# A change to a kernel

A Trainium2 kernel in Tile for eight cores. Each change is traced through the code before it is run; then its result is given, and at the end why.

## The inputs

From the reference program:

~~~python
D_MODEL = 1024
BATCH = 1
SEQ = 2048
DEPTH = 2
DEC_BATCH = 1
DEC_SEQ = 256
PAST_LEN = 128
N_MIXERS = 2
N_ATTN_LAYERS = (DEPTH + 1) // 2
N_MLSTM_LAYERS = DEPTH // 2
ATTN_HEADS = 16
ATTN_KV_HEADS = 4
ATTN_GROUP = ATTN_HEADS // ATTN_KV_HEADS
ATTN_HEAD_DIM = D_MODEL // ATTN_HEADS
ATTN_WIDTH = ATTN_HEADS * ATTN_HEAD_DIM
ATTN_KV_WIDTH = ATTN_KV_HEADS * ATTN_HEAD_DIM
ATTN_IN = 2 * ATTN_WIDTH + 2 * ATTN_KV_WIDTH
WINDOW = 128
BLOCK = 128
ROPE_THETA = 10000.0
MLSTM_HEADS = 4
MLSTM_V_DIM = D_MODEL // MLSTM_HEADS
MLSTM_QK_DIM = MLSTM_V_DIM // 2
MLSTM_WIDTH = MLSTM_HEADS * MLSTM_V_DIM
MLSTM_QK_WIDTH = MLSTM_HEADS * MLSTM_QK_DIM
MLSTM_N_GATES = 4 * MLSTM_HEADS
MLSTM_IN = 2 * MLSTM_QK_WIDTH + 3 * MLSTM_WIDTH + MLSTM_N_GATES
CHUNK = 64
EPS = 1e-6
NEG_INIT = -1e30
kernel_name = 'hybrid_swa_mlstm_bidir_encoder'
_drawn_inputs = setup_float32
def setup_float32(seed: int = 0) -> dict:
    key = jax.random.key(0)
    ks = jax.random.split(key, 14)
    f32 = jnp.float32
    x_prompt = jax.random.normal(ks[0], (BATCH, SEQ, D_MODEL), f32)
    x_sample = jax.random.normal(ks[1], (DEC_BATCH, DEC_SEQ, D_MODEL), f32)
    norm_g = 1.0 + 0.02 * jax.random.normal(ks[2], (DEPTH, D_MODEL), f32)
    attn_w_in = jax.random.normal(ks[3], (N_ATTN_LAYERS, D_MODEL, ATTN_IN), f32) * D_MODEL ** -0.5
    attn_sink = 0.5 * jax.random.normal(ks[4], (N_ATTN_LAYERS, ATTN_HEADS), f32)
    attn_w_out = jax.random.normal(ks[5], (N_ATTN_LAYERS, ATTN_WIDTH, D_MODEL), f32) * ATTN_WIDTH ** -0.5
    mlstm_w_in = jax.random.normal(ks[6], (N_MLSTM_LAYERS, D_MODEL, MLSTM_IN), f32) * D_MODEL ** -0.5
    ig_bias = 0.1 * jax.random.normal(ks[7], (N_MLSTM_LAYERS, 2, MLSTM_HEADS), f32)
    fg_bias = jnp.linspace(3.0, 6.0, MLSTM_HEADS, dtype=f32)[None, None, :] + 0.1 * jax.random.normal(ks[8], (N_MLSTM_LAYERS, 2, MLSTM_HEADS), f32)
    mlstm_gate_bias = jnp.stack([ig_bias[:, 0], fg_bias[:, 0], ig_bias[:, 1], fg_bias[:, 1]], axis=1).reshape(N_MLSTM_LAYERS, MLSTM_N_GATES)
    mlstm_head_norm = 1.0 + 0.02 * jax.random.normal(ks[9], (N_MLSTM_LAYERS, MLSTM_WIDTH), f32)
    mlstm_w_out = jax.random.normal(ks[10], (N_MLSTM_LAYERS, MLSTM_WIDTH, D_MODEL), f32) * MLSTM_WIDTH ** -0.5
    final_norm_g = 1.0 + 0.02 * jax.random.normal(ks[11], (D_MODEL,), f32)
    return {'x_prompt': x_prompt, 'x_sample': x_sample, 'norm_g': norm_g,
            'attn_w_in': attn_w_in, 'attn_sink': attn_sink, 'attn_w_out': attn_w_out,
            'mlstm_w_in': mlstm_w_in, 'mlstm_gate_bias': mlstm_gate_bias,
            'mlstm_head_norm': mlstm_head_norm, 'mlstm_w_out': mlstm_w_out,
            'final_norm_g': final_norm_g}
def setup_float32(seed=0):
    import zlib
    import numpy as np
    out = dict(_drawn_inputs(seed))
    spreads = {}
    factors = {'norm_g': 2.82, 'attn_sink': 64.0, 'mlstm_head_norm': 25.545, 'final_norm_g': 7.992}
    for name, (base, spread) in spreads.items():
        noise = np.random.default_rng([zlib.crc32(name.encode()), seed]).standard_normal(out[name].shape)
        drawn = base * np.exp(spread * noise) if base else spread * noise
        out[name] = __import__('jax').numpy.asarray(drawn.astype(out[name].dtype))
    for name, factor in factors.items():
        out[name] = (out[name] * factor).astype(out[name].dtype)
    return out
def setup_inputs():
    return {k: jnp.asarray(v).astype(jnp.bfloat16) for k, v in setup_float32(0).items()}
~~~

## The kernel

This version passes the check below. Parts that the changes do not touch are left out, as marked.

~~~python
import math
import numpy as np
import ml_dtypes
import concourse.bass as bass
import concourse.tile as tile
from concourse import mybir
from concourse.replica_groups import get_cc_xor_peer_info
F32 = mybir.dt.float32
BF = mybir.dt.bfloat16
H = mybir.dt.float16
ALU = mybir.AluOpType
AF = mybir.ActivationFunctionType
# ... lines 13 to 18 left out
def _tables():
# ... lines 20 to 41 left out
    ident = np.eye(128, dtype=np.float32)
# ... lines 43 to 45 left out
    selu = np.zeros((128, 8, 128), np.float32)
# ... lines 47 to 50 left out
    tri = np.triu(np.ones((128, 128), np.float32))
    cbf = np.concatenate([ident, swap, selu.reshape(128, 1024), tri, tri.T], axis=1)
# ... lines 53 to 60 left out
    return mask.astype(bf), rope, cbf.astype(bf), cf, pc
def kernel(tc, ins, outs):
    nc = tc.nc
    P = 128
    mask_d, rope_d, cbf_d, cf_d, pc_d = [nc.inline_tensor(t, name=n) for t, n in zip(_tables(), ["mk", "rp", "cb", "cf", "pc"])]
# ... lines 66 to 73 left out
    with es:
        cpool = es.enter_context(tc.sbuf_pool(name="const", bufs=1))
        wpool = es.enter_context(tc.sbuf_pool(name="wts", bufs=1))
        apool = es.enter_context(tc.sbuf_pool(name="acts", bufs=1))
        tmp = es.enter_context(tc.sbuf_pool(name="tmp", bufs=2))
        ps = es.enter_context(tc.psum_pool(name="ps", bufs=2))
        esA = contextlib.ExitStack()
        ta = esA.enter_context(tc.sbuf_pool(name="tmpA", bufs=2))
        pa = esA.enter_context(tc.sbuf_pool(name="attn", bufs=1))
        pid_s = nc.sync.partition_id()
        pid_a = nc.partition_id([mybir.EngineType.SP, mybir.EngineType.Activation])
        zw = cpool.tile([P, P], H, name="zw")
        nc.gpsimd.memset(zw[:], 0.0)
        epsc = cpool.tile([P, 1], F32, name="epsc")
        nc.gpsimd.memset(epsc[:], EPS)
        xt = [None] * 3
        xt[1] = pa.tile([P, 1024], BF, name="xt1")[:]
        xt[2] = pa.tile([P, 1024], BF, name="xt2")[:]
        xso = pa.tile([32, 1024], BF, name="xso")
        xpb = xp.rearrange("(b p) d -> b p d", p=P)
        xs32 = xs.rearrange("(b p) d -> b p d", p=32)
        def dynload(dst, view, idx, eng):
            eng.dma_start(dst, view[bass.ds(idx, 1), :, :].rearrange("a p d -> (a p) d"))
        def rep_load(dst, src_row, n, eng):
            eng.dma_start(dst, src_row.broadcast_to([P, n]))
        cbf = cpool.tile([P, 256 + 1024 + 256], BF, name="cbf")
        identh = cpool.tile([P, P], H, name="identh")
        grep = cpool.tile([P, 3, 1024], BF, name="grep")
        wq = wpool.tile([P, 8, 1024], BF, name="wq", tag="S1")
        wz = wpool.tile([P, 8, 1024], BF, name="wz", tag="S3")
        wkv = pa.tile([P, 8, 512], BF, name="wkv")
        wiv = wi_d.rearrange("(k p) c -> p k c", p=P)
        ropet = pa.tile([P, 2, 288], F32, name="ropet")
        maskt = pa.tile([P, 1024], BF, name="maskt")
        identf = cpool.tile([P, 128], F32, name="identf")
        pc = cpool.tile([P, 274], F32, name="pc")
        sinkb = cpool.tile([P, 20], BF, name="sinkb")
        gbias = cpool.tile([P, 1], BF, name="gbias")
        nc.gpsimd.memset(gbias[:], 0.0)
        hnb = cpool.tile([P, 8], BF, name="hnb")
        mi = wpool.tile([P, 8, 2064], BF, name="mi", tag="S0")
        miv = mi_d.rearrange("(k p) c -> p k c", p=P)
        ropev = rope_d[bass.ds(pid_s, 1), :, :, :].rearrange("o p a b -> (o p) a b")
        q = nc.sync
        dynload(xt[1], xpb, pid_s * 2, q)
        rep_load(grep[:, 0, :], ins["norm_g"][0:1, :], 1024, nc.scalar)
# ... lines 120 to 130 stand in the diff
        q.dma_start(wq[:, :, 512:1024], wiv[:, :, 512:1024])
        q.dma_start(wz[:, :, 0:512], wiv[:, :, 1536:2048])
        q.dma_start(maskt[:], mask_d[bass.ds(pid_s, 1), :, :].rearrange("o p a -> (o p) a"))
# ... lines 134 to 141 stand in the diff
        nc.gpsimd.memset(mhalf[:], -0.5)
        sum4 = cpool.tile([P, 32], H, name="sum4")
        nsink = cpool.tile([P, 20], F32, name="nsink")
        psink = cpool.tile([P, 20], F32, name="psink")
        gbf = cpool.tile([P, 1], F32, name="gbf")
        hn4 = cpool.tile([P, 8], F32, name="hn4")
        wg = cpool.tile([P, 8, P], BF, name="wg")
        nc.gpsimd.memset(wg[:], 0.0)
        def sink_prep():
            nc.vector.tensor_copy(psink[:, 0:16].rearrange("p (g h j) -> p g h j", g=4, h=2), sinkb[:, 0:16].rearrange("p (g j h) -> p g h j", g=4, h=2))
            for b in range(4):
                nc.vector.tensor_copy(psink[32 * b:32 * b + 32, 16:20].unsqueeze(2), psink[32 * b:32 * b + 32, 0:16].rearrange("p (g b) -> p g b", b=4)[:, :, b:b + 1])
            nc.vector.tensor_scalar(nsink[:], psink[:], -1.0, None, ALU.mult)
        def late_prep():
            nc.vector.tensor_tensor(sum4[:], identh[:, 0:32], identh[:, 32:64], ALU.add)
            nc.vector.tensor_tensor(sum4[:], sum4[:], identh[:, 64:96], ALU.add)
            nc.vector.tensor_tensor(sum4[:], sum4[:], identh[:, 96:128], ALU.add)
# ... lines 159 to 161 left out
            nc.vector.tensor_scalar(hn4[:], hnb[:], 0.25, None, ALU.mult)
        def powr(dst, src, n):
            w = dst.shape[-1]
            nc.gpsimd.tensor_scalar(dst, src, EPS, None, ALU.add)
            nc.gpsimd.tensor_tensor(dst, dst, mhalf[0:n, 0:w], ALU.pow)
        rot_n = [0]
        def psum(shape, dt, tag):
            if not isinstance(tag, str):
                rot_n[0] += 1
                tag = tag[rot_n[0] % len(tag)]
            return ps.tile(shape, dt, name=tag, tag=tag)
        def rsq(dst, src, n):
            nc.scalar.activation(dst, src, AF.Sqrt, bias=epsc[0:n, 0:1])
            nc.vector.reciprocal(dst, dst)
        def norm_scale(x_ap, n, gi, mode):
            sq = tmp.tile([P, 1024], BF, name="sq", tag="sq")
            ss = tmp.tile([P, 1], F32, name="ss", tag="ss", bufs=4)
            rs = tmp.tile([P, 1], F32, name="rs", tag="rs", bufs=4)
            if mode == "dve":
                nc.vector.tensor_tensor_reduce(sq[0:n], x_ap, x_ap, 1.0 / 1024, 0.0, ALU.mult, ALU.add, ss[0:n])
            else:
                nc.scalar.activation(sq[0:n], x_ap, AF.Square, scale=1.0 / 32, accum_out=ss[0:n])
            if mode == "pool":
# ... lines 185 to 191 stand in the diff
            xn = norm_scale(x_ap, n, gi, mode)
# ... lines 193 to 207 stand in the diff
        kso = pa.tile([P, 4, 32], H, name="kso")
        kds = pa.tile([P, 8, 128], H, name="kds")
        vso = pa.tile([32, 256], H, name="vso")
        vsr = pa.tile([32, 8, 256], H, name="vsr")
        vts = pa.tile([P, 2, 256], H, name="vts")
        def rope_apply(dst, raw, rot):
            t1 = ta.tile([P, 288], F32, name="t1", tag="t1")
            t2 = ta.tile([P, 288], F32, name="t2", tag="t2")
            nc.vector.tensor_tensor(t1[:], rot[:], ropet[:, 1, :], ALU.mult)
            nc.vector.tensor_tensor(t2[:], raw[:], ropet[:, 0, :], ALU.mult)
            nc.vector.tensor_tensor(dst, t1[:], t2[:], ALU.add)
# ... lines 219 to 221 left out
        def proj_rope(w_ap_of_k, dst):
            acc = psum([P, 288], F32, ("acc", "s"))
            proj_fm(w_ap_of_k, xn_o, 0, 288, acc[:])
            raw = ta.tile([P, 288], H, name="qraw", tag="qraw")
            nc.scalar.copy(raw[:], acc[:])
            rot = psum([P, 288], F32, "o")
            nc.tensor.matmul(rot[:], swap, raw[:], start=True, stop=True)
            rope_apply(dst, raw, rot)
        with tc.collective(replica_groups=GROUPS, shared_outs=[kv[:, 0, :], kv[:, 3, :], kds[:], vsr[:]], sems=3) as cc:
            for p in range(2):
                proj_rope(lambda k: wkv[:, k, 128 * p:128 + 128 * p], kT[:, p, :])
            for i, (n0, n) in enumerate(((0, 128), (128, 128), (256, 32))):
                acc = psum([P, 256], F32, ("acc", "s"))
                for k in range(8):
                    nc.tensor.matmul(acc[0:n], xn_o[:, k, n0:n0 + n], wkv[:, k, 256:512], start=(k == 0), stop=(k == 7))
                nc.scalar.copy(kv[:, 1 + i, 512:768] if i < 2 else vso[:], acc[0:n])
            for p in range(2):
                for g in range(2):
                    for hf in range(2):
                        eng = nc.vector if hf == 0 else nc.gpsimd
                        u = 2 * p + g
                        eng.tensor_copy(kv[64 * hf:64 * hf + 64, 1:3, 128 * u:128 * u + 128], kT[64 * g:64 * g + 64, p, 0:256].rearrange("p (s t) -> p s t", s=2))
                        eng.tensor_copy(kso[64 * hf:64 * hf + 64, u, :], kT[64 * g:64 * g + 64, p, 256:288])
            for arm in tc.SwitchCoreId([mybir.EngineType.Pool]):
                r = arm.logical % 8
                across = get_cc_xor_peer_info(arm.logical, 4, node_id_4=arm.node_id_4).peer_dma_mask
                for d, src, dst in ((1, 2, 0), (7, 1, 3)):
# ... lines 249 to 251 left out
                    cc.remote_dma(kv[:, dst, :], kv[:, src, :], remote_sem=cc.sems[0], pid=peer.peer_pid, routing_id=peer.peer_routing_id, dma_engine_mask=mask)
            cc.wait_inc(cc.sems[0], 16, acquire=[kv[:, 0, :], kv[:, 3, :]])
            i1 = cc.remote_dma_broadcast_einops(kds[:], kso[:].rearrange("p g t -> p (g t)"), remote_sem=cc.sems[1], repeat="R p f -> S p R f")
            cc.wait_inc(cc.sems[1], i1, acquire=[kds[:]])
            i2 = cc.remote_dma_broadcast_einops(vsr[:], vso[:], remote_sem=cc.sems[2], repeat="R p f -> S p R f")
# ... lines 257 to 263 left out
        wo = wpool.tile([P, 8, 1024], BF, name="wo", tag="S1")
# ... lines 265 to 270 left out
        for lo in range(0, 2048, 512):
# ... lines 272 to 278 left out
        def zproj(p, a):
            acc = psum([P, 288], F32, "acc")
            proj_fm(lambda k: wz[:, k, 128 * (4 * p + a):128 + 128 * (4 * p + a)], xn_o, 0, 288, acc[:])
            th = ta.tile([P, 288], H, name="th", tag="th")
# ... lines 283 to 301 left out
        def softmax_chunk(p, g, qb, fill=()):
# ... lines 303 to 307 left out
            for n_, i in enumerate((0, 2, 1, 3)):
                hf, jj = i // 2, i % 2
# ... lines 310 to 315 left out
        def pv_chunk(p, g, qb, pb, negm, den):
            u = 2 * p + g
            o_ps = psum([P, 2, P], F32, "o")
            for kb in range(3):
                pt = psum([P, 4, P], H, "pt")
# ... lines 321 to 329 left out
            for i in range(4):
                hf, jj = i // 2, i % 2
# ... lines 332 to 348 left out
        def pv_sample(pb, negm, den):
# ... lines 350 to 352 left out
            for kb in range(2):
                pt = psum([P, 4, P], H, "pt")
# ... lines 355 to 369 left out
        def proj32(x, w_of_k, w, pool):
            acc = psum([P, 512], F32, "acc")
            for kk in range(2):
                for g in range(4):
                    nc.tensor.matmul(acc[32 * g:32 * g + 32, 0:w], x[:, 4 * kk + g, 256:288], w_of_k(4 * kk + g), start=(kk == 0), stop=(kk == 1))
            par = pool.tile([P, 512], H, name="par", tag="par")
            nc.scalar.copy(par[:, 0:w], acc[:, 0:w])
            acc2 = psum([32, 512], F32, "acc")
            nc.tensor.matmul(acc2[:, 0:w], sum4[:], par[:, 0:w], start=True, stop=True)
            return acc2
        TT = ((0, 128), (128, 128), (256, 32))
# ... lines 381 to 384 left out
        def vproj(i, pool):
            t0, n = TT[i]
# ... lines 387 to 397 left out
        def oproj(i, hf):
            t0, n = TT[i]
# ... lines 400 to 406 left out
        def onorm(i):
            t0, n = TT[i]
# ... lines 409 to 442 left out
        pm = es.enter_context(tc.sbuf_pool(name="mls", bufs=1, reuse_waits="tile"))
        tm = es.enter_context(tc.sbuf_pool(name="tmpM", bufs=2, reuse_waits="tile"))
        mo = wpool.tile([P, 8, 1024], BF, name="mo", tag="S1")
        q.dma_start(mo[:], mo_d.rearrange("(k p) c -> p k c", p=P))
        R = 36
        eps = epsc[:, 0:1]
# ... lines 449 to 473 left out
        for r0, rev in ((0, False), (32, True)):
# ... lines 475 to 477 left out
        for r0, rev in ((0, False), (32, True)):
# ... lines 479 to 489 left out
        with tc.collective(replica_groups=GROUPS, shared_outs=[G[:]], sems=1) as cc:
            inc = cc.remote_dma_broadcast_einops(G[:], SC[:], remote_sem=cc.sems[0], repeat="R p c -> S p R c")
            cc.wait_inc(cc.sems[0], inc, acquire=[G[:]])
        mq = pm.tile([P, 4, 288], H, name="mq")
        mk = pm.tile([P, 4, 288], H, name="mk")
        for h in range(4):
            acc = psum([P, 288], F32, "acc")
            proj_fm(lambda k: mi[:, k, 512 + 128 * h:640 + 128 * h], xn1, 0, 288, acc[:])
            nc.scalar.activation(mk[:, h, :], acc[:], AF.Copy, scale=128.0 ** -0.5)
        kt = [pm.tile([P, 4, P], H, name=f"kt{i}") for i in range(3)]
        vproj(1, tm)
        for i, (t0, n) in enumerate(TT):
            tp = psum([P, 4, P], H, "pt")
            for h in range(4):
                nc.tensor.transpose(tp[0:n, h, :], mk[:, h, t0:t0 + n], ident)
            nc.vector.tensor_copy(kt[i][0:n], tp[0:n])
        MS = pm.tile([R, 2, 9], F32, name="MS")
        nc.vector.memset(MS[:], 0.0)
        for s in range(2):
            nc.vector.memset(MS[0:4, s, 0:1], NEG)
            nc.vector.memset(MS[32:36, s, 8:9], NEG)
            nc.vector.tensor_tensor_scan(MS[0:4, s, 1:9], G[0:4, :, s], G[0:4, :, 2 + s], NEG, ALU.add, ALU.max)
            nc.vector.tensor_tensor_scan(MS[32:36, s, 0:8][:, ::-1], G[32:36, :, s][:, ::-1], G[32:36, :, 2 + s][:, ::-1], NEG, ALU.add, ALU.max)
        mt = pm.tile([R, 2, 9], F32, name="mt")
        min_ = pm.tile([R, 2], F32, name="min_")
        nc.vector.tensor_tensor(mt[:], MS[:], pc[0:R, 0:18].rearrange("p (s c) -> p s c", s=2), ALU.mult)
        nc.vector.reduce_sum(min_[:], mt[:], axis=AX.X)
        M, W, EN = CM, FA, FG
        mu = pm.tile([R, 2], F32, name="mu")
        nmu = pm.tile([R, 2], F32, name="nmu")
        nc.vector.tensor_tensor(mu[:], min_[:], AM[:], ALU.max)
        nc.vector.tensor_scalar(nmu[:], mu[:], -1.0, None, ALU.mult)
        for s, (lo, hi) in enumerate(SEG):
            nc.scalar.activation(W[:, lo:hi], A[:, lo:hi], AF.Exp, bias=nmu[:, s:s + 1])
        for s, (lo, hi) in enumerate(SEG):
            nc.vector.tensor_scalar(M[:, lo:hi], CM[:, lo:hi], min_[:, s:s + 1], None, ALU.max)
        nc.vector.tensor_tensor(EN[:], M[:], B[:], ALU.add)
        nc.scalar.activation(EN[:], EN[:], AF.Exp, scale=-1.0)
        cols = [pm.tile([P, 3, 64], F32, name=f"cols{i}") for i in range(3)]
        for i, (t0, n) in enumerate(TT):
            tp = psum([P, 3, R], F32, "pt")
            for j, src in enumerate((A, W, EN)):
                nc.tensor.transpose(tp[0:n, j, :], src[:, t0:t0 + n], identf[0:R, 0:R])
            nc.vector.tensor_copy(cols[i][0:n, :, 0:R], tp[0:n])
        CS = pm.tile([P, 8, 2, 2, 130], H, name="CS", tag="cs")
        CR = pm.tile([P, 8, 2, 2, 130], H, name="CR", tag="cr")
        SD = pm.tile([P, 8, 2, 2, 130], H, name="SD", tag="sd")
# ... lines 537 to 540 left out
        for h in range(4):
            for d in range(2):
                r = h + 32 * d
                for s in range(2):
                    cps = psum([P, 257], F32, ("o", "s"))
                    tl = (0, 1) if s == 0 else (2,)
                    for i in tl:
                        n = TT[i][1]
                        kw = tm.tile([P, P], H, name="kw", tag="kw", bufs=4)
                        nc.vector.tensor_scalar(kw[0:n], kt[i][0:n, h, :], cols[i][0:n, 1, r:r + 1], None, ALU.mult)
                        nc.tensor.matmul(cps[:], kw[0:n], V1[i][0:n, h, 0:257], start=(i == tl[0]), stop=(i == tl[-1]))
                    nc.scalar.copy(CS[:, 2 * h, d, s, 0:129], cps[:, 0:129])
                    nc.scalar.copy(CS[:, 2 * h + 1, d, s, 0:128], cps[:, 129:257])
        with tc.collective(replica_groups=GROUPS, shared_outs=[CR[:].rearrange("p u d s c -> p u (d s c)")], sems=1) as cc:
            crv = CR[:].rearrange("p u d s c -> p u (d s c)")
            inc = cc.remote_dma_broadcast_einops(crv, CS[:].rearrange("p u d s c -> p u (d s c)"), remote_sem=cc.sems[0], rearrange="R P S F -> S P R F")
            cc.wait_inc(cc.sems[0], inc, acquire=[crv])
        for h in range(4):
            acc = psum([P, 288], F32, "acc")
# ... lines 560 to 567 stand in the diff
        nc.vector.tensor_tensor(MHL[64:64 + R], M[:], MHL[0:R], ALU.subtract)
        SP = pm.tile([R, 2, 8], F32, name="SP")
        nc.gpsimd.memset(SP[:], 0.0)
        for r0, i0, o0 in ((0, 0, 1), (32, 1, 0)):
            nc.vector.tensor_tensor(SP[r0:r0 + 4], MS[r0:r0 + 4, :, i0:i0 + 8], MS[r0:r0 + 4, :, o0:o0 + 8], ALU.subtract)
            nc.vector.tensor_tensor(SP[r0:r0 + 4], SP[r0:r0 + 4], G[r0:r0 + 4, :, 0:2].rearrange("p c s -> p s c"), ALU.add)
        nc.scalar.activation(SP[:], SP[:], AF.Exp)
        sps = psum([P, 2, 16], F32, "acc")
        for d in range(2):
            nc.tensor.matmul(sps[:, d, :], pc[0:R, 18 + 128 * d:146 + 128 * d], SP[:].rearrange("p s c -> p (s c)"), start=True, stop=True)
# ... lines 578 to 584 stand in the diff
            nc.scalar.activation(th[:], acc[:], AF.Tanh, scale=0.5)
# ... lines 586 to 638 stand in the diff
            for u in range(8):
                nc.tensor.matmul(sr[:, u, :], selu[:, u, 0:32], MHL[:, 256:288], start=True, stop=True)
            eas = tm.tile([32, 8, 32], F32, name="eas", tag="ea")
            for d in range(2):
                nc.vector.tensor_tensor(eas[:, 4 * d:4 * d + 4, :], sr[:, 4 * d:4 * d + 4, :], cols[2][0:32, 0, 32 * d:32 * d + 4].unsqueeze(2).to_broadcast([32, 4, 32]), ALU.add)
            nc.vector.tensor_scalar(eas[:], eas[:], 0.0, None, ALU.min)
            es_ = tm.tile([32, 8, 32], H, name="es_", tag="e")
            nc.scalar.activation(es_[:], eas[:], AF.Exp)
            ss_ = psum([32, 4, 32], F32, "pt")
            for h in range(4):
                nc.tensor.matmul(ss_[:, h, :], mk[:, h, 256:288], mq[:, h, 256:288], start=True, stop=True)
            sms = tm.tile([32, 8, 32], H, name="sms", tag="sdg")
            for d in range(2):
                nc.vector.tensor_tensor(sms[:, 4 * d:4 * d + 4, :], ss_[:], tri[0:32, d:d + 1, 0:32].to_broadcast([32, 4, 32]), ALU.mult)
            nc.vector.tensor_tensor(PTs[:], es_[:], sms[:], ALU.mult)
        LOC = {(0, 0): {0: 128}, (0, 1): {0: 0, 1: 256}, (1, 0): {0: 0, 1: 256}, (1, 1): {1: 128}}
        den = psum([P, 3, 2, 4], F32, "s")
        zero = pm.tile([1, P], H, name="zero")
        nc.gpsimd.memset(zero[:], 0.0)
        nc.tensor.matmul(den[:].rearrange("p i d h -> p (i d h)"), zero[:], zero[:, 0:24], start=True, stop=False)
        def intra(i, h, d):
            u = h + 4 * d
            if i == 2:
                return [(PTs[:, u, :], 2, 32)]
            return [(PT[:, u, o:o + 128], kk, 128) for kk, o in LOC[d, i].items()]
        def den_intra(h):
            for i, (t0, n) in enumerate(TT):
                for d in range(2):
                    for j, (l, kk, kn) in enumerate(intra(i, h, d)):
                        nc.tensor.matmul(den[0:n, i, d, h:h + 1], l, V1[kk][0:kn, h, 128:129], start=False, stop=False)
# ... lines 669 to 674 stand in the diff
        p_gen_sample()
        CI = pm.tile([P, 8, 2, 2, 130], H, name="CI", tag="cs")
        civ = CI[:].rearrange("p u d s c -> p u (d s c)")
        for step in range(7):
            for d in range(2):
                c = step if d == 0 else 7 - step
                nx = c + 1 if d == 0 else c - 1
                for s in range(2):
                    if d == 1 and s == 1:
                        nc.gpsimd.tensor_scalar(SD[:, nx, d, s, 0:129], SD[:, c, d, s, 0:129], spr[:, d, s, c:c + 1], None, ALU.mult)
                        nc.gpsimd.tensor_tensor(SD[:, nx, d, s, 0:129], SD[:, nx, d, s, 0:129], CR[:, c, d, s, 0:129], ALU.add)
                    else:
                        nc.vector.scalar_tensor_tensor(SD[:, nx, d, s, 0:129], SD[:, c, d, s, 0:129], spr[:, d, s, c:c + 1], CR[:, c, d, s, 0:129], ALU.mult, ALU.add)
        with tc.collective(replica_groups=GROUPS, shared_outs=[civ], sems=1) as cc:
            inc = cc.remote_dma_broadcast_einops(civ, SD[:].rearrange("p u d s c -> p u (d s c)"), remote_sem=cc.sems[0], rearrange="R P S F -> S P R F")
            cc.wait_inc(cc.sems[0], inc, acquire=[civ])
        for h in range(1, 4):
            if h < 3:
                ozgate(2 * h)
            p_gen(h, 0)
            p_gen(h, 1)
# ... lines 696 to 702 stand in the diff
        all1 = wpool.tile([P, 8, 1024], BF, name="all1", tag="S3")
        alls = pm.tile([P, 2, 1024], BF, name="alls", tag="cr")
        rn = pm.tile([P, 3, 2, 4], F32, name="rn")
        dummy = pm.tile([P, 1], F32, name="dummy")
        def den_inter():
            for i in range(3):
                t0, n = TT[i]
                s = 0 if i < 2 else 1
                for d in range(2):
                    for h in range(4):
                        nc.tensor.matmul(den[0:n, i, d, h:h + 1], qx[:, h + 4 * d, t0:t0 + n], CI[:, 2 * h, d, s, 128:129], start=False, stop=False)
            nc.tensor.matmul(den[:].rearrange("p i d h -> p (i d h)"), zero[:], zero[:, 0:24], start=False, stop=True)
        def den_tile(i):
            t0, n = TT[i]
            dm = tm.tile([P, 2, 4], F32, name="dm", tag="dm")
            nc.vector.tensor_tensor(dm[0:n], den[0:n, i], cols[i][0:n, 2, :].rearrange("p (d h) -> p d h", d=2)[:, :, 0:4], ALU.max)
            nc.vector.scalar_tensor_tensor(dm[0:n], den[0:n, i], -1.0, dm[0:n], ALU.mult, ALU.max)
            nc.vector.reciprocal(rn[0:n, i], dm[0:n])
        def num_head(i, h):
            t0, n = TT[i]
            s = 0 if i < 2 else 1
            np_ = psum([P, 2, 256], F32, ("o", "pt"))
            for d in range(2):
                for j, (l, kk, kn) in enumerate(intra(i, h, d)):
                    nc.tensor.matmul(np_[0:n, d, :], l, V1[kk][0:kn, h, 0:258].rearrange("p (a c) -> p a c", a=2)[:, :, 0:128], start=(j == 0), stop=False)
                nc.tensor.matmul(np_[0:n, d, :], qx[:, h + 4 * d, t0:t0 + n], CI[:, 2 * h:2 * h + 2, d, s, 0:128], start=False, stop=True)
# ... lines 729 to 740 stand in the diff
            rs = tm.tile([P, 4], F32, name="rs4", tag="rs4")
            rsq(rs[0:n], hss[0:n, i], n)
            dgr = tm.tile([P, 4, P], H, name="dgr", tag="dgr")
# ... lines 744 to 759 stand in the diff
                sq = tmp.tile([P, 1024], BF, name="sq", tag="sq")
                ss = tm.tile([P, 2], F32, name="ss", tag="ss")
                ssl[i] = sq, ss
# ... lines 763 to 769 stand in the diff
                    nc.tensor.matmul(acc[0:n, :], hg[:, k, t0:t0 + n], mo[:, k, c], start=(k == 0), stop=(k == 7))
            nc.vector.tensor_tensor(x1[i][0:n, c], acc[0:n, :], x1[i][0:n, c], ALU.add)
            nc.scalar.activation(sq[0:n, c], x1[i][0:n, c], AF.Square, scale=1.0 / 32, accum_out=ss[0:n, hf:hf + 1])
            if i < 2:
                nc.gpsimd.tensor_tensor(x1g[0:n, c], x1[i][0:n, c], grep[0:n, 2, c], ALU.mult)
        def out_fin(i):
            t0, n = TT[i]
            sq, ss = ssl[i]
            rs = tm.tile([P, 1], F32, name="rs", tag="rs")
            nc.vector.tensor_tensor(ss[0:n, 0:1], ss[0:n, 0:1], ss[0:n, 1:2], ALU.add)
            rsq(rs[0:n], ss[0:n, 0:1], n)
            if i == 2:
                nc.vector.scalar_tensor_tensor(ysm[:], x1[2][0:n, :], rs[0:n, 0:1], grep[0:n, 2, :], ALU.mult, ALU.mult)
            else:
                nc.scalar.activation(yp[0:n, i, 0:512], x1g[0:n, 0:512], AF.Copy, scale=rs[0:n, 0:1])
                nc.vector.tensor_scalar(yp[0:n, i, 512:1024], x1g[0:n, 512:1024], rs[0:n, 0:1], None, ALU.mult)
        outp = outs[0][0].rearrange("(r i p) c -> i p r c", r=8, i=2)
        with tc.collective(replica_groups=GROUPS, shared_outs=[all0[:], all1[:], alls[:]], sems=6) as cc:
            def gather(i):
                buf = (all0, all1, alls)[i]
                for arm in tc.SwitchCoreId([mybir.EngineType.Pool]):
                    r = arm.logical % 8
                    if r == 0:
                        cc.wait_entry_barrier(synchronizes=[all0[:], all1[:], alls[:]])
                        for part, ranks in enumerate(((1, 2, 3), (4, 5, 6, 7))):
# ... lines 795 to 797 left out
                    else:
                        peer = get_cc_xor_peer_info(arm.logical, r, node_id_4=arm.node_id_4)
                        dst = buf[:, r, :] if i < 2 else alls[32 * (r % 4):32 * (r % 4) + 32, r // 4, :]
                        src = yp[:, i, :] if i < 2 else ysm[:]
                        cc.remote_dma(dst, src, remote_sem=cc.sems[2 * i + r // 4], pid=peer.peer_pid, routing_id=peer.peer_routing_id, dma_engine_mask=peer.peer_dma_mask)
            def store(i):
                with tc.If((pid_s if i < 2 else pid_a) == 0):
                    if i < 2:
                        nc.sync.dma_start(outp[i][:, 1:4, :], (all0, all1)[i][:, 1:4, :])
                        nc.sync.dma_start(outp[i][:, 4:8, :], (all0, all1)[i][:, 4:8, :])
# ... lines 808 to 851 stand in the diff
~~~

## The check

Each version is built for the chip and then run in the instruction-level simulator with its race detector on. The run must end, and the outputs must be finite and agree with the reference within bounds. A version can fail by a data race, a semaphore race, a deadlock, NaN or inf, wrong values, a read of memory that it has not written, or a refusal by the build. The simulator fills memory that was never written with NaN and refuses most reads of bytes that still belong to an earlier tile. Tile gives a tile its slot at its first write; tiles of one tag take their slots in the order in which the code first writes them, while other ready work may be reordered; a deadlock over slots is found when the kernel is built.

## Change 1, to the kernel above

~~~diff
--- before.py
+++ after.py
@@ -120,11 +120,6 @@
         dynload(xt[2], xpb, pid_s * 2 + 1, q)
         nc.scalar.dma_start(cbf[:, 0:256], cbf_d[:, 0:256])
         dynload(xso[:], xs32, pid_s, q)
-        warm = cpool.tile([P, 1], F32, name="warm")
-        nc.scalar.activation(warm[:], epsc[:], AF.Sqrt)
-        wps = ps.tile([P, 4, P], F32, name="wps", tag="o")
-        for n_ in range(44):
-            nc.tensor.matmul(wps[:, n_ % 4, :], zw[:], zw[:], start=True, stop=True)
         q.dma_start(wkv[:], wiv[:, :, 1024:1536])
         q.dma_start(ropet[:], ropev)
         q.dma_start(wq[:, :, 0:512], wiv[:, :, 0:512])
@@ -134,8 +129,6 @@
         q.dma_start(sinkb[:, 0:16], ins["attn_sink"][0:1, :].broadcast_to([P, 16]))
         q.dma_start(wz[:, :, 512:1024], wiv[:, :, 2048:2560])
         ident05 = cpool.tile([P, P], H, name="ident05")
-        nc.vector.tensor_scalar(ident05[:], cbf[:, 0:128], 0.5, None, ALU.mult)
-        nc.vector.tensor_copy(identh[:], cbf[:, 0:128])
         ident, swap, selu = identh[:], cbf[:, 128:256], cbf[:, 256:1280].rearrange("p (u m) -> p u m", u=8)
         tri = cbf[:, 1280:1536].rearrange("p (d t) -> p d t", d=2)
         mhalf = cpool.tile([P, 8], F32, name="mhalf")
@@ -185,7 +178,7 @@
                 powr(rs[0:n], ss[0:n], n)
             else:
                 rsq(rs[0:n], ss[0:n], n)
-            xn = tmp.tile([P, 1024], H, name="xn", tag="xn")
+            xn = tmp.tile([P, 1024], H, name="xn", tag="xn", bufs=3)
             nc.vector.scalar_tensor_tensor(xn[0:n], x_ap, rs[0:n, 0:1], grep[0:n, gi, :], ALU.mult, ALU.mult)
             return xn
         def norm_transpose(x_ap, n, gi, dst, mode):
@@ -193,15 +186,28 @@
             tp = psum([P, 8, P], H, "pt")
             for k in range(8):
                 nc.tensor.transpose(tp[:, k, 0:n], xn[0:n, 128 * k:128 * k + 128], ident[0:n, 0:n])
-            if mode == "pool":
-                nc.scalar.copy(dst, tp[:, :, 0:n])
-            else:
-                nc.scalar.copy(dst[:, 0:5, :], tp[:, 0:5, 0:n])
-                nc.vector.tensor_copy(dst[:, 5:8, :], tp[:, 5:8, 0:n])
+            nc.scalar.copy(dst, tp[:, :, 0:n])
         xn_o = pa.tile([P, 8, 288], H, name="xn_o")
-        norm_transpose(xt[1], P, 0, xn_o[:, :, 0:128], "act")
-        norm_transpose(xt[2], P, 0, xn_o[:, :, 128:256], "act")
-        norm_transpose(xso[:], 32, 0, xn_o[:, :, 256:288], "dve")
+        warm = cpool.tile([P, 1], F32, name="warm")
+        wps = ps.tile([P, 4, P], F32, name="wps", tag="o")
+        def warm_pe(k):
+            for n_ in range(k):
+                nc.tensor.matmul(wps[:, n_ % 4, :], zw[:], zw[:], start=True, stop=True)
+        with tc.manual_schedule(engines={mybir.EngineType.PE, mybir.EngineType.Activation, mybir.EngineType.DVE}):
+            nc.scalar.activation(warm[:], epsc[:], AF.Sqrt)
+            nc.vector.tensor_copy(identh[:], cbf[:, 0:128])
+            warm_pe(56)
+            xns = [norm_scale(x, n, 0, "act") for x, n in ((xt[1], P), (xt[2], P), (xso[:], 32))]
+            nc.vector.tensor_scalar(ident05[:], cbf[:, 0:128], 0.5, None, ALU.mult)
+            for i, (t0, n) in enumerate(((0, 128), (128, 128), (256, 32))):
+                tp = psum([P, 8, P], H, "pt")
+                for k in range(8):
+                    nc.tensor.transpose(tp[:, k, 0:n], xns[i][0:n, 128 * k:128 * k + 128], ident[0:n, 0:n])
+                warm_pe((8, 8, 6)[i])
+                if i < 2:
+                    nc.scalar.copy(xn_o[:, :, t0:t0 + n], tp[:, :, 0:n])
+                else:
+                    nc.vector.tensor_copy(xn_o[:, :, t0:t0 + n], tp[:, :, 0:n])
         qT = pa.tile([P, 8, 288], H, name="qT")
         kT = pa.tile([P, 2, 288], H, name="kT")
         kv = pa.tile([P, 4, 768], H, name="kv")
@@ -560,8 +566,10 @@
             proj_fm(lambda k: mi[:, k, 128 * h:128 * h + 128], xn1, 0, 288, acc[:])
             nc.scalar.copy(mq[:, h, :], acc[:])
         XR = pm.tile([R, 288], H, name="XR")
+        xr_d = nc.dram_tensor("xr_d", [R, 288], H)
         for s, (lo, hi) in enumerate(SEG):
             nc.scalar.activation(XR[:, lo:hi], M[:, lo:hi], AF.Exp, scale=-1.0, bias=min_[:, s:s + 1])
+        q.dma_start(xr_d[:, :], XR[:])
         MHL = pm.tile([P, 288], BF, name="MHL")
         nc.gpsimd.memset(MHL[:], 0.0)
         nc.vector.tensor_copy(MHL[0:R], M[:])
@@ -578,7 +586,7 @@
         spr = pm.tile([P, 2, 2, 8], F32, name="spr")
         nc.vector.tensor_copy(spr[:], sps[:].rearrange("p d (s c) -> p d s c", s=2))
         gm = pm.tile([P, 8, 288], H, name="gm")
-        def ozgate(j):
+        def ozgate(j, defer=False):
             acc = psum([P, 288], F32, "acc")
             proj_fm(lambda k: mzw[:, k, 128 * j:128 * j + 128], xn1, 0, 288, acc[:])
             th = tm.tile([P, 288], H, name="th", tag="th")
@@ -586,53 +594,56 @@
             zs = tm.tile([P, 288], H, name="zs", tag="zs")
             nc.scalar.activation(zs[:], acc[:], AF.Copy, scale=hn4[:, j:j + 1])
             u = tm.tile([P, 288], H, name="u", tag="u")
-            nc.vector.scalar_tensor_tensor(u[:], th[:], 1.0, zs[:], ALU.add, ALU.mult)
             acc2 = psum([P, 288], F32, "acc")
             proj_fm(lambda k: mow[:, k, 128 * j:128 * j + 128], xn1, 0, 288, acc2[:])
             to = tm.tile([P, 288], H, name="to", tag="to")
             nc.scalar.activation(to[:], acc2[:], AF.Tanh, scale=0.5)
-            nc.vector.scalar_tensor_tensor(gm[:, j, :], to[:], 1.0, u[:], ALU.add, ALU.mult)
+            def fin():
+                nc.vector.scalar_tensor_tensor(u[:], th[:], 1.0, zs[:], ALU.add, ALU.mult)
+                nc.vector.scalar_tensor_tensor(gm[:, j, :], to[:], 1.0, u[:], ALU.add, ALU.mult)
+            if defer:
+                return fin
+            fin()
         late = wpool.tile([P, 16512], H, name="late", tag="S0")
         carve = [0]
         def take(n, spec, **kw):
             v = late[:, carve[0]:carve[0] + n].rearrange(spec, **kw)
             carve[0] += n
             return v
-        SM = take(3072, "p (h b t) -> p h b t", h=4, b=6)
+        SM = take(2048, "p (h b t) -> p h b t", h=4, b=4)
+        xrb = take(2304, "p (u t) -> p u t", u=8)
         PT = take(3072, "p (u t) -> p u t", u=8)
         qx = take(2304, "p (u t) -> p u t", u=8)
         hs = take(3072, "p (i h v) -> p i h v", i=3, h=4)
         hg = take(2304, "p (k t) -> p k t", k=8)
         hss = pm.tile([P, 3, 4], F32, name="hss")
+        maskm = pm.tile([P, 2, P], BF, name="maskm")
+        nc.gpsimd.tensor_scalar(maskm[:], tri, 1.0, 30000.0, ALU.subtract, ALU.mult)
+        for d in range(2):
+            q.dma_start(xrb[:, 4 * d:4 * d + 4, :], xr_d[32 * d:32 * d + 4, :].unsqueeze(0).broadcast_to([P, 4, 288]))
         def s_gen(h):
             sp_ = psum([P, 4, 128], F32, "pt")
             rhs = mq[:, h, 0:256].rearrange("p (b t) -> p b t", b=2)[:, ::-1, :]
-            for kk in range(2):
-                nc.tensor.matmul(sp_[:, 2 * kk:2 * kk + 2, :], mk[:, h, 128 * kk:128 * kk + 128], rhs, start=True, stop=True)
-            sd = tm.tile([P, 2, 128], H, name="sdg", tag="sdg")
-            nc.scalar.copy(sd[:], sp_[:, 1:3, :])
-            nc.scalar.copy(SM[:, h, 0:6:5, :], sp_[:, 0:4:3, :])
-            for d in range(2):
-                nc.gpsimd.tensor_tensor(SM[:, h, 1 + 2 * d:3 + 2 * d, :], sd[:], tri[:, d:d + 1, :].to_broadcast([P, 2, 128]), ALU.mult)
+            nc.tensor.matmul(sp_[:, 0:2, :], mk[:, h, 0:128], rhs, start=True, stop=True)
+            nc.tensor.matmul(sp_[:, 2:4, :], mk[:, h, 128:256], rhs, start=True, stop=True)
+            nc.scalar.copy(SM[:, h, :, :], sp_[:])
         def p_gen(h, d):
             u = h + 4 * d
             r = h + 32 * d
             rp = psum([P, 288], F32, "pt")
             nc.tensor.matmul(rp[:], selu[:, u, :], MHL[:], start=True, stop=True)
-            ea = tm.tile([P, 3, 128], F32, name="ea", tag="ea")
-            rev = rp[:, 0:256].rearrange("p (b t) -> p b t", b=2)[:, ::-1, :]
-            if d == 0:
-                nc.vector.tensor_scalar(ea[:, 0:2, :], rev, cols[0][:, 0, r:r + 1], 0.0, ALU.add, ALU.min)
-                nc.vector.tensor_scalar(ea[:, 2, :], rp[:, 128:256], cols[1][:, 0, r:r + 1], 0.0, ALU.add, ALU.min)
-            else:
-                nc.vector.tensor_scalar(ea[:, 0, :], rp[:, 0:128], cols[0][:, 0, r:r + 1], 0.0, ALU.add, ALU.min)
-                nc.vector.tensor_scalar(ea[:, 1:3, :], rev, cols[1][:, 0, r:r + 1], 0.0, ALU.add, ALU.min)
-            e = tm.tile([P, 384], H, name="e", tag="e")
-            nc.scalar.activation(e[:], ea[:].rearrange("p b t -> p (b t)"), AF.Exp)
-            nc.vector.tensor_tensor(PT[:, u, :], e[:], SM[:, h, 3 * d:3 * d + 3, :].rearrange("p b t -> p (b t)"), ALU.mult)
-            rq = psum([P, 288], F32, "pt")
-            nc.tensor.matmul(rq[:], selu[0:R, u, :], XR[:], start=True, stop=True)
-            nc.vector.scalar_tensor_tensor(qx[:, u, :], rq[:], -1.0, mq[:, h, :], ALU.mult, ALU.mult)
+            ea = tm.tile([P, 2, 128], F32, name="ea", tag="ea")
+            e = tm.tile([P, 3, 128], H, name="e", tag="e")
+            diag = ((0, 1, 0), (1, 2, 128)) if d == 0 else ((0, 0, 0), (1, 1, 128))
+            for kk, b_, t0 in diag:
+                nc.vector.scalar_tensor_tensor(ea[:, kk, :], rp[:, t0:t0 + 128], cols[kk][:, 0, r:r + 1], maskm[:, d, :], ALU.add, ALU.min)
+            kk, b_, t0 = (0, 0, 128) if d == 0 else (1, 2, 0)
+            nc.scalar.activation(e[:, b_, :], rp[:, t0:t0 + 128], AF.Exp, bias=cols[kk][:, 0, r:r + 1])
+            lo = diag[0][1]
+            nc.scalar.activation(e[:, lo:lo + 2, :], ea[:], AF.Exp)
+            nc.vector.tensor_tensor(PT[:, u, :], e[:].rearrange("p b t -> p (b t)"), SM[:, h, d:d + 3, :].rearrange("p b t -> p (b t)"), ALU.mult)
+        def qx_gen(d):
+            nc.gpsimd.tensor_tensor(qx[:, 4 * d:4 * d + 4, :], xrb[:, 4 * d:4 * d + 4, :], mq[:], ALU.mult)
         PTs = pm.tile([32, 8, 32], H, name="PTs")
         def p_gen_sample():
             sr = psum([32, 8, 32], F32, "pt")
@@ -669,6 +680,8 @@
         for h in range(4):
             s_gen(h)
         ozgate(0)
+        qx_gen(0)
+        qx_gen(1)
         p_gen(0, 0)
         p_gen(0, 1)
         ozgate(1)
@@ -696,7 +709,6 @@
             if h < 3:
                 ozgate(2 * h + 1)
             den_intra(h - 1)
-        den_intra(3)
         yp = pm.tile([P, 2, 1024], BF, name="yp", tag="sd")
         ysm = pm.tile([32, 1024], BF, name="ysm")
         all0 = wpool.tile([P, 8, 1024], BF, name="all0", tag="S2")
@@ -729,12 +741,15 @@
             t1 = tm.tile([P, 256], F32, name="ht1", tag="ht1")
             nc.scalar.activation(t1[0:n], np_[0:n, 0, :], AF.Copy, scale=rn[0:n, i, 0, h:h + 1])
             nc.vector.scalar_tensor_tensor(hs[0:n, i, h, :], np_[0:n, 1, :], rn[0:n, i, 1, h:h + 1], t1[0:n], ALU.mult, ALU.add)
-            sq = tmp.tile([P, 1024], BF, name="sq", tag="sq")
+        def num_sq(i, h):
+            t0, n = TT[i]
             if h % 2 == 0:
-                nc.scalar.activation(sq[0:n, 0:256], hs[0:n, i, h, :], AF.Square, scale=1.0 / 16, accum_out=hss[0:n, i, h:h + 1])
+                sq = tm.tile([P, 256], BF, name="sqa", tag="sqa")
+                nc.scalar.activation(sq[0:n], hs[0:n, i, h, :], AF.Square, scale=1.0 / 16, accum_out=hss[0:n, i, h:h + 1])
             else:
-                nc.vector.tensor_tensor_reduce(sq[0:n, 0:256], hs[0:n, i, h, :], hs[0:n, i, h, :], 1.0 / 256, 0.0, ALU.mult, ALU.add, hss[0:n, i, h:h + 1])
-        x1g = late[:, 14464:16512].bitcast(F32)
+                sq = tm.tile([P, 256], BF, name="sqd", tag="sqd")
+                nc.vector.tensor_tensor_reduce(sq[0:n], hs[0:n, i, h, :], hs[0:n, i, h, :], 1.0 / 256, 0.0, ALU.mult, ALU.add, hss[0:n, i, h:h + 1])
+        x1g = late[:, 2048:4096].bitcast(F32)
         dgrs = {}
         def prep(i):
             t0, n = TT[i]
@@ -744,16 +759,27 @@
             for h in range(4):
                 nc.vector.tensor_scalar(dgr[0:n, h, 0:n], ident[0:n, 0:n], rs[0:n, h:h + 1], None, ALU.mult)
             dgrs[i] = dgr
-        def gate_t(i):
+        def gate_t(i, kks=(0, 1)):
             t0, n = TT[i]
             dgr = dgrs[i]
-            for kk in range(2):
+            for kk in kks:
                 tp = psum([P, 4, P], F32, "pt")
                 for k in range(4):
                     h = 2 * kk + k // 2
                     nc.tensor.matmul(tp[:, k, 0:n], hs[0:n, i, h, 128 * (k % 2):128 * (k % 2) + 128], dgr[0:n, h, 0:n], start=True, stop=True)
                 nc.vector.tensor_tensor(hg[:, 4 * kk:4 * kk + 4, t0:t0 + n], tp[:, :, 0:n], gm[:, 4 * kk:4 * kk + 4, t0:t0 + n], ALU.mult)
         ssl = {}
+        pars = []
+        def out2_mm(hf):
+            acc = psum([P, 512], F32, "acc")
+            for kk in range(2):
+                for g in range(4):
+                    nc.tensor.matmul(acc[32 * g:32 * g + 32, :], hg[:, 4 * kk + g, 256:288], mo[:, 4 * kk + g, 512 * hf:512 * hf + 512], start=(kk == 0), stop=(kk == 1))
+            return acc
+        def out2_par(acc):
+            par = tm.tile([P, 512], H, name="par", tag="par")
+            nc.scalar.copy(par[:], acc[:])
+            pars.append(par)
         def out_half(i, hf):
             t0, n = TT[i]
             if hf == 0:
@@ -763,7 +789,8 @@
             sq, ss = ssl[i]
             c = slice(512 * hf, 512 * hf + 512)
             if i == 2:
-                acc = proj32(hg, lambda k: mo[:, k, c], 512, tm)
+                acc = psum([32, 512], F32, "o")
+                nc.tensor.matmul(acc[:], sum4[:], pars[hf][:], start=True, stop=True)
             else:
                 acc = psum([P, 512], F32, "acc")
                 for k in range(8):
@@ -808,44 +835,66 @@
                     else:
                         nc.scalar.dma_start(outs[1][0][32:128, :], alls[32:128, 0, :])
                         nc.scalar.dma_start(outs[1][0][128:256, :], alls[:, 1, :])
-            den_inter()
-            for i in range(3):
-                den_tile(i)
-            ozgate(6)
-            ozgate(7)
-            for h in range(4):
-                num_head(0, h)
-                if h == 0:
-                    nc.scalar.activation(dummy[:], gm[:, 7, 0:1], AF.Sqrt, scale=0.0, bias=eps)
-            num_head(1, 0)
-            prep(0)
-            num_head(1, 1)
-            gate_t(0)
-            num_head(1, 2)
-            out_half(0, 0)
-            num_head(1, 3)
-            out_half(0, 1)
-            prep(1)
-            gate_t(1)
-            out_fin(0)
+            with tc.manual_schedule(engines={mybir.EngineType.PE, mybir.EngineType.Activation, mybir.EngineType.DVE}):
+                f6 = ozgate(6, True)
+                f7 = ozgate(7, True)
+                nc.scalar.activation(dummy[:], PT[:, 7, 0:1], AF.Sqrt, scale=0.0, bias=eps)
+                den_intra(3)
+                den_inter()
+                den_tile(0)
+                num_head(0, 0)
+                f6()
+                num_head(0, 1)
+                num_sq(0, 0)
+                den_tile(1)
+                den_tile(2)
+                num_head(0, 2)
+                num_sq(0, 1)
+                f7()
+                num_head(0, 3)
+                num_sq(0, 2)
+                num_head(1, 0)
+                num_sq(0, 3)
+                prep(0)
+                num_head(1, 1)
+                num_sq(1, 0)
+                gate_t(0, (0,))
+                num_head(1, 2)
+                num_sq(1, 1)
+                gate_t(0, (1,))
+                num_head(1, 3)
+                num_sq(1, 2)
+                num_head(2, 0)
+                num_sq(1, 3)
+                prep(1)
+                num_head(2, 1)
+                num_sq(2, 0)
+                out_half(0, 0)
+                gate_t(1)
+                num_sq(2, 1)
+                out_half(0, 1)
+                out_fin(0)
+                num_head(2, 2)
+                num_head(2, 3)
+                num_sq(2, 2)
+                num_sq(2, 3)
+                prep(2)
+                out_half(1, 0)
+                gate_t(2)
+                out_half(1, 1)
+                accs = [out2_mm(hf) for hf in range(2)]
+                out_fin(1)
+                for acc in accs:
+                    out2_par(acc)
+                out_half(2, 0)
+                out_half(2, 1)
+                out_fin(2)
             nc.sync.dma_start(outp[0][:, 0, :], yp[:, 0, :])
             gather(0)
             store(0)
-            num_head(2, 0)
-            num_head(2, 1)
-            out_half(1, 0)
-            out_half(1, 1)
-            num_head(2, 2)
-            num_head(2, 3)
-            out_fin(1)
             nc.sync.dma_start(outp[1][:, 0, :], yp[:, 1, :])
             gather(1)
             store(1)
-            prep(2)
-            gate_t(2)
-            out_half(2, 0)
-            out_half(2, 1)
-            out_fin(2)
             nc.scalar.dma_start(outs[1][0][0:32, :], ysm[:])
             gather(2)
             store(2)
~~~

### Trace

1. Hunks in order. (a) The 44 warm-up matmuls and the Sqrt warm-up leave their place. (b) The writes of `ident05` and `identh` move. (c) Tag `xn` gets `bufs=3`. (d) Norm and transposes go into a manual schedule of PE, Activation and DVE, with `wps` in PSUM tag `o`. (e) New DRAM tensor `xr_d` is written from `XR`. (f) `ozgate` may defer its two DVE operations. (g) `late` is carved anew: `SM` has four blocks and `xrb` is added. (h) `maskm` and `qx_gen` are added, and `s_gen` and `p_gen` are rewritten. (i) `den_intra(3)` moves. (j) `num_sq` is split out with tags `sqa`, `sqd`; `x1g` moves. (k) `gate_t` is splittable; `out2_mm`/`out2_par` replace `proj32` in the last tile. (l) The tail becomes a manual schedule, with gathers and stores after it.

2. Is `ident` read before its bytes exist? `ident = identh[:]` is only a view. The first printed reader is the transpose, traced after `nc.vector.tensor_copy(identh[:], cbf[:, 0:128])`. `ident05` is written before the tail of that block. The uses of `identh` between lie inside `late_prep`, a function body. Closed.

3. Can the first manual block lock? PE: 56 warm matmuls, transposes 0, 8 warm, transposes 1, 8 warm, transposes 2, 6 warm. Tag `pt` has two slots, so the third `tp` waits for the copy of `tp` 0. That copy is on Activation, behind the warm-up Sqrt and three Square/Sqrt pairs only. DVE order is the `identh` copy, reciprocal and scale, three times, then `ident05`, then the last copy. All three `xn` are live at once, and there are three slots. `ss` and `rs` have four. `wps` holds one `o` slot until its last warm matmul, and nothing else in the block wants `o`. No cycle.

4. Shapes: trip i=2 has n=32 and copies `tp[:, :, 0:32]` into `xn_o[:, :, 256:288]`, both [128, 8, 32]. Other callers of `norm_transpose` get one Activation copy of the whole `dst`; the values are the same.

5. `xr_d`: `q.dma_start(xr_d[:, :], XR[:])` writes and `q.dma_start(xrb[:, 4 * d:4 * d + 4, :], xr_d[...])` reads, both on the sync queue. The Trainium skill, on DMA engines, says one queue does not order such a pair; the reader must wait for the first completion. Whether it does depends on the framework following the DRAM tensor's accesses as it follows those of tiles. The framework orders RAW from recorded accesses of the instructions, but `xr_d` comes from `nc.dram_tensor`, not from a DRAM pool. No printed line shows it untracked, and none adds a wait by hand. This stays an open risk.

6. Data through it: `XR` is all 36 rows by 288 columns, covered by the `SEG` pieces; the old matmul took all of `XR` as its operand too. Row 32d+h goes to u = 4d+h. For u=6 (d=1, h=2) the row is 34. No cast, so the sync queue is legal. The source repeats, which the DMA rules permit.

7. Sign of `qx`: before, `rq` times -1 times `mq`. `rp` is added to a column of A and clamped at 0, so `selu` must yield -M; `rq` was then -XR, and the old result was XR·mq. The new `qx` is `xrb` times `mq`. They agree.

8. `late`: 2048 + 2304 + 3072 + 2304 + 3072 + 2304 = 15104, below 16512. `x1g` takes 2048:4096, inside `xrb` (2048 to 4352). The last reads of `xrb` are `qx_gen`, long before `out_half(0, 0)`, and both are views of one tile. `den_inter` reads all of `qx` before that point as well. The bitcast gives 1024 floats, as needed.

9. Block order of `SM`: reversed rhs gives block 0 = (kk0, t128), 1 = (kk0, t0), 2 = (kk1, t128), 3 = (kk1, t0). For d=0, `SM[:, h, 0:3]` against `LOC`: kk0 for tile 1 at 0, kk0 for tile 0 at 128, kk1 for tile 1 at 256. It matches. For d=1, blocks 1 to 3: kk0 tile 0 at 0, kk1 tile 1 at 128, kk1 tile 0 at 256. It matches.

10. `e`: for d=0 the diagonals fill `e` 1:3 and the other activation fills `e` 0; for d=1 they fill 0:2 and 2. All three are written. `maskm` is 0 or about -30000, so min clamps kept entries at 0 and sends the rest to exp = 0. The tri index per direction is unchanged.

11. Is the missing clamp on the off-diagonal block harmful? There every kept time comes after the source in its direction, so A - M is at most 0 apart from the rounding of the two-part bf16 M. `Exp` of a slightly positive number stays near 1. Operands are legal: one PSUM input, a [P, 1] pointer and an SBUF mask. GpSimd's new operations touch SBUF only.

12. Tail, `acc`: order is gates 6 and 7 (four tiles), O00, O01, O10, O11, then the two `accs`. Gate 7 needs gate 6's tiles read by Activation, which comes before. O10 waits for the add of O00, ahead on DVE. The `accs` wait for the adds of O10 and O11, both before `out_fin(1)`. `th`, `zs` and `to` keep two live tiles in two slots until `f6` and `f7`; nothing asks for a third.

13. Tail, `o`/`pt`, with the first head on `o`: the `pt` sequence is N01, N03, N11, G0a, G0b, N13, N21, G1a, G1b, N23, G2a, G2b. G0b waits for N11's reader, which stands before G0a's multiply on DVE. N13 waits for G0a's multiply, before `hs` of N13. N23 waits for G1a's, also before. With the other parity: N00, N02, N10, G0a, N12, G0b, N20, G1a, G1b, N22, G2a, G2b; each reader again precedes. The two last `o` tiles follow the heads.

14. Activation against DVE: `prep(0)` needs square (0,3) on DVE, which follows `hs` (1,0), which needs `t1` (1,0), and that stands before the Sqrt of `prep(0)`. `prep(1)` has the same shape with (2,0). `ht1` has two slots: `t1` (0,2) waits for `hs` (0,0). `out_fin(0)` needs both squares and the GpSimd products; Activation then reaches `t1` (2,2), and DVE waits on that only afterwards. `dgr` 2 waits for the readers of `dgr` 0, done. No cycle.

15. `den`: the bits are cleared once by the zero matmul over 24 columns; `den_intra(3)` precedes the closing matmul in `den_inter`, and `den_tile` follows. `dummy` reads `PT[:, 7, 0:1]`, written by `p_gen(3, 1)`, finite times 0. `gm` 4 to 7 is complete after `f7`, before the multiply of `gate_t(0, (1,))`.

16. Last tile: `out2_mm` opens a group per 32-partition quadrant, so each start clears only its own. Two `par` tiles, two slots; `sum4` then folds them. Gathers come after `out_fin` and read `yp`, `ysm` already written; the semaphore indices are unchanged.

17. Space: `xn` +2 KiB, `sqa`/`sqd` +2 KiB, `maskm` +0.5 KiB, `ea` -1 KiB. The total cannot be formed from the printed lines, and the growth is small.

18. Weighing: layouts, signs, slots and engine orders close. The riskiest access is the reload of `xrb` from `xr_d`, ordered only if the framework follows the DRAM tensor; the access pair `xr_d[:, :]` and `xr_d[32 * d:32 * d + 4, :]` on one named tensor is what it would record. A pass is expected, with a DRAM race as the main alternative and a space refusal next.

Verdict before the run: it passes the check (chance of passing: 73 in 100).

### Result

The version passed the check.

## Why change 1 passed

A near version produced NaN or inf:

~~~text
concourse.bass_interp.WorkerFailure: Worker process crashed during simulation: 1 (exit code 1), 2 (exit code 1), 3 (exit code 1), 4 (exit code 1), 5 (exit code 1), 6 (exit code 1), 7 (exit code 1), 8 (exit code 1)
Worker 1 raised bass_rust.NonfiniteError: the PE array's copy of I-3495's weights has 277 nan elements, 1.690673828125%
(The other workers' errors are in this exception's `raised`, and on stderr.)
~~~

From that version to this one:

~~~diff
--- before.py
+++ after.py
@@ -750,5 +750,5 @@
                 sq = tm.tile([P, 256], BF, name="sqd", tag="sqd")
                 nc.vector.tensor_tensor_reduce(sq[0:n], hs[0:n, i, h, :], hs[0:n, i, h, :], 1.0 / 256, 0.0, ALU.mult, ALU.add, hss[0:n, i, h:h + 1])
-        x1g = late[:, 14464:16512].bitcast(F32)
+        x1g = late[:, 2048:4096].bitcast(F32)
         dgrs = {}
         def prep(i):
~~~

The easiest place to break was the re-carved `late`. Its views are hand-cut from one tile, so two overlapping views mean overwritten data, not a refusal. The old carve ended at 3072 + 3072 + 2304 + 3072 + 2304 = 13824, so `late[:, 14464:16512]` was free. The new `SM` of 2048 and `xrb` of 2304 move the end to 15104, and `hg` now covers 12800 to 15104.

In the near version `x1g` still starts at 14464, so its first 640 elements lie inside `hg`. `out_half(0, 0)` writes its first 512 floats, elements 14464 to 15488. `out_half(0, 1)` then loads `hg[:, k, t0:t0 + n]` as weights: k=6 at 14528 to 14656 and k=7 at 14816 to 14944, both overwritten by fp32 bits read as fp16. The message counts 277 NaN weights, and 277 of 128 × 128 = 16384 is its 1.69 percent. The instruction is likely the k=6 matmul; the message does not name the line.

`x1g = late[:, 2048:4096].bitcast(F32)` lies inside `xrb` (2048 to 4352), whose last readers are the two `qx_gen` calls, long finished in the dataflow. The rule comes from the code's own arithmetic.

The trace in hindsight. The forecast was right. Step 8 decided it: it summed the carve to 15104, put `x1g` at 2048:4096 inside `xrb`, and named `qx_gen` as the last reader. It did not say that the old offset would now fall in `hg`, but its sums hold that. Step 7 inferred the sign from the clamp because the `selu` lines are left out; step 11 rested on the left-out making of `A` and `CM`, from which the printed lines make `M`. Step 5's open doubt, whether the `xr_d` write and read are ordered, is settled for the check by the pass, not for a chip. Step 17's space doubt is settled: the build accepted it. Step 18 ranked the `xr_d` reload as riskiest, while the near version broke at the `x1g` offset.

To carry over. When a change resizes or adds views carved from one tile, sum the carve again and compare every hard-coded offset into that tile with the new ends. For an offset that reuses a view's bytes, find that view's last reader.
